# A change to a kernel

A Trainium2 kernel in Tile. Each change is traced through the code before it is run; then its result is given, and at the end why.

## The inputs

From the reference program:

~~~python
D_MODEL = 2048
BATCH = 1
SEQ = 512
DEPTH = 1
CONV_WIDTH = D_MODEL // 2
CONV_KERNEL = 31
ATTN_WIDTH = D_MODEL - CONV_WIDTH
N_HEADS = 16
HEAD_DIM = ATTN_WIDTH // N_HEADS
MIX_WIDTH = CONV_WIDTH + ATTN_WIDTH
DILATED_PATTERNS = ((128, 1), (512, 4), (2048, 16))
SPLITS = (CONV_WIDTH, CONV_WIDTH, CONV_WIDTH, ATTN_WIDTH, ATTN_WIDTH, ATTN_WIDTH, ATTN_WIDTH)
IN_WIDTH = sum(SPLITS)
SPLIT_POINTS = tuple(int(i) for i in np.cumsum(SPLITS)[:-1])
RMS_EPS = 1e-6
LN_EPS = 1e-5
MASK_VALUE = -1e30
kernel_name = "hybrid_conformer_conv_dilated_attn"
_drawn_inputs = setup_inputs
def setup_inputs(seed: int = 0) -> dict:
    key = jax.random.key(seed)
    ks = jax.random.split(key, 13)
    f32 = jnp.float32
    nrm = lambda k, shape, scale: jax.random.normal(k, shape, f32) * scale
    return {
        "x": nrm(ks[0], (BATCH, SEQ, D_MODEL), 1.0),
        "norm_g": 1.0 + nrm(ks[1], (DEPTH, D_MODEL), 0.02),
        "w_in": nrm(ks[2], (DEPTH, D_MODEL, IN_WIDTH), D_MODEL ** -0.5),
        "conv_w": nrm(ks[3], (DEPTH, CONV_KERNEL, CONV_WIDTH), CONV_KERNEL ** -0.5),
        "conv_b": nrm(ks[4], (DEPTH, CONV_WIDTH), 0.01),
        "conv_norm_g": 1.0 + nrm(ks[5], (DEPTH, CONV_WIDTH), 0.02),
        "conv_norm_b": nrm(ks[6], (DEPTH, CONV_WIDTH), 0.01),
        "conv_pw_w": nrm(ks[7], (DEPTH, CONV_WIDTH, CONV_WIDTH), CONV_WIDTH ** -0.5),
        "conv_pw_b": nrm(ks[8], (DEPTH, CONV_WIDTH), 0.01),
        "q_norm_g": 1.0 + nrm(ks[9], (DEPTH, HEAD_DIM), 0.02),
        "k_norm_g": 1.0 + nrm(ks[10], (DEPTH, HEAD_DIM), 0.02),
        "w_out": nrm(ks[11], (DEPTH, MIX_WIDTH, D_MODEL), MIX_WIDTH ** -0.5),
    }
def setup_inputs(seed=0):
    import zlib
    import numpy as np
    out = dict(_drawn_inputs(seed))
    spreads = {}
    factors = {'norm_g': 6.809,
     'conv_b': 36.335,
     'conv_norm_g': 33.959,
     'conv_norm_b': 64.0,
     'conv_pw_b': 52.396,
     'q_norm_g': 8.0,
     'k_norm_g': 8.0}
    for name, (base, spread) in spreads.items():
        noise = np.random.default_rng([zlib.crc32(name.encode()), seed]).standard_normal(out[name].shape)
        drawn = base * np.exp(spread * noise) if base else spread * noise
        out[name] = jnp.asarray(drawn.astype(out[name].dtype))
    for name, factor in factors.items():
        out[name] = (out[name] * factor).astype(out[name].dtype)
    return out
~~~

## The kernel

This version passes the check below.

~~~python
import math
from contextlib import ExitStack
import numpy as np
import concourse.bass as bass
import concourse.tile as tile
from concourse import mybir
from concourse._compat import with_exitstack
F32 = mybir.dt.float32
R32 = mybir.dt.float32r
F16 = mybir.dt.float16
I32 = mybir.dt.int32
AF = mybir.ActivationFunctionType
OP = mybir.AluOpType
AX = mybir.AxisListType
P = 128
S = 512
D = 2048
C = 1024
KC = D // P
NT = S // P
TAPS = 31
DH = 64
KP = 2
WF = 3
SLOTS = 22
LP = 5
WARM = 8
HP_SPLIT = 20
NORM_SLOT = 1
NORM_WAIT = 4
LAG_V = 4
RATES = {"conv": (2.1, 1.25), "att": (1.25, 1.1)}
RMS_EPS = 1e-6
LN_EPS = 1e-5
QK_SHIFT = 10
P_SHIFT = 14
V_SHIFT = 14
KINDS = ["vg"] * 4 + ["q", "k", "v", "bg"] * 2 + ["ag"] * 2
def count_table():
    d = 384 + np.arange(P)[:, None] - np.arange(S)[None, :]
    n = np.zeros(d.shape)
    for window, step in ((128, 1), (512, 4), (2048, 16)):
        n += (d >= 0) & (d <= window) & (d % step == 0)
    return np.where(n > 0, np.log(np.maximum(n, 1.0)), -1e30).astype(np.float32)
@with_exitstack
def layer(ctx: ExitStack, tc: tile.TileContext, xt, w1, w2, w3, g_in, conv_w, conv_b,
          ln_g, ln_b, pw_b, q_g, k_g, table, out):
    nc = tc.nc
    V, A, G, T = nc.vector, nc.scalar, nc.gpsimd, nc.tensor
    pool = lambda name, bufs, **kw: ctx.enter_context(tc.tile_pool(name=name, bufs=bufs, **kw))
    PS = bass.MemoryType.PSUM
    const = pool("const", 1)
    wf_pool = pool("wf", WF)
    wh_pool = pool("wh", 3)
    wl_pool = pool("wl", 3)
    slots = pool("slots", SLOTS)
    tmp = pool("tmp", 4)
    small = pool("small", 4)
    qk_pool = pool("qk", 3)
    v_pool = pool("v", 1)
    att = pool("att", 2)
    lin_ps = pool("lin_ps", LP, space=PS)
    s_ps = pool("s_ps", 7 - LP, space=PS)
    o_ps = pool("o_ps", 1, space=PS)
    def slot(name):
        return slots.tile([P, S], F32, name=name, tag="slot")
    def temp(name, dt=F32, shape=None):
        return tmp.tile(shape or [P, S], dt, name=name, tag="tmp")
    ones = const.tile([P, P], F32, name="ones")
    V.memset(ones, 1.0)
    gcol = const.tile([P, KC], F32, name="gcol")
    nc.scalar.dma_start(gcol, g_in)
    A.activation(small.tile([P, 1], F32, name="warm", bufs=1), ones[:, 0:1], AF.Copy)
    cw = const.tile([P, 8, TAPS], F32, name="cw")
    cb = const.tile([P, 8], F32, name="cb")
    lng = const.tile([P, 8], F32, name="lng")
    lnb = const.tile([P, 8], F32, name="lnb")
    pwb = const.tile([P, 8], F32, name="pwb")
    qg = const.tile([P, DH], F32, name="qg")
    kg = const.tile([P, DH], F32, name="kg")
    tab = const.tile([P, S], F32, name="tab")
    wz = const.tile([P, P], F16, name="wz")
    G.memset(wz, 0.0)
    wps = s_ps.tile([P, S], F32, name="ps_s")
    for _ in range(WARM):
        T.matmul(wps, wz, wz[:, None, :].to_broadcast([P, NT, P]), start=True, stop=True)
    def load_consts():
        for t, src in ((cw, conv_w), (cb, conv_b), (lng, ln_g), (lnb, ln_b), (pwb, pw_b), (tab, table)):
            nc.sync.dma_start(t, src)
        for t, src in ((qg, q_g), (kg, k_g)):
            nc.gpsimd.dma_start(t, src.partition_broadcast(P))
    half = const.tile([P, 1], F32, name="half")
    G.memset(half, -0.5)
    jp = temp("jp", I32, [P, P])
    G.iota(jp, pattern=[[1, P]], base=0, channel_multiplier=-1)
    ident = const.tile([P, P], F16, name="ident")
    V.tensor_scalar(ident, jp, 0.0, None, op0=OP.is_equal)
    gmax = const.tile([P, 1], F32, name="gmax")
    ginv = const.tile([P, 1], F32, name="ginv")
    gp = qg
    sc = const.tile([P, 1], F32, name="sc")
    nsc = const.tile([P, 1], F32, name="nsc")
    def rsqrt(ap):
        G.tensor_tensor(ap, ap, half.to_broadcast(list(ap.shape)), op=OP.pow)
    def pow2_floor(ap):
        V.tensor_scalar(ap, ap, 1e-30, None, op0=OP.max)
        V.tensor_scalar(ap.bitcast(I32), ap.bitcast(I32), 0x7F800000, None, op0=OP.bitwise_and)
    def score_consts():
        V.tensor_mul(gp, qg, kg)
        V.tensor_reduce(gmax, gp, axis=AX.X, op=OP.max, apply_absolute_value=True)
        pow2_floor(gmax)
        V.reciprocal(ginv, gmax)
        V.tensor_scalar(gp, gp, ginv, None, op0=OP.mult)
        f = 2.0 ** (-2 * QK_SHIFT) * DH ** -0.5
        V.tensor_scalar(sc, gmax, f, None, op0=OP.mult)
        V.tensor_scalar(nsc, gmax, -f, None, op0=OP.mult)
        V.tensor_scalar(tab, tab, ginv, 1.0 / f, op0=OP.mult, op1=OP.mult)
    steps = [(w1, g, p, KINDS[g]) for g in range(14) for p in range(KC // KP)]
    steps += [(w2, g, p, "pw") for g in range(2) for p in range(8 // KP)]
    steps += [(w3, g, p, "wo") for g in range(4) for p in range(KC // KP)]
    loaded, parts = {}, {}
    def load(s):
        if s < len(steps):
            w, g, p, _ = steps[s]
            t = wf_pool.tile([P, KP, S], F32, name="wf")
            if s == 0:
                for kk in range(KP):
                    nc.sync.dma_start(t[:, kk, :], w[g, :, kk, :])
            else:
                nc.sync.dma_start(t, w[g, :, p * KP:(p + 1) * KP, :])
            loaded[s] = t
    def split(s):
        if s < len(steps):
            t = loaded.pop(s)
            h = wh_pool.tile([P, KP, S], R32, name="wh")
            l = wl_pool.tile([P, KP, S], R32, name="wl")
            for c in [slice(kk, kk + 1) for kk in range(KP)] if s == 0 else [slice(0, KP)]:
                A.activation(h[:, c, :], t[:, c, :], AF.Copy)
                V.tensor_tensor(l[:, c, :], t[:, c, :], h[:, c, :].bitcast(F32), op=OP.subtract)
            parts[s] = (h, l)
    def split_rows(src, h, l):
        A.activation(h, src, AF.Copy)
        V.tensor_tensor(l, src, h.bitcast(F32), op=OP.subtract)
    big = pool("big", 2 * KC)
    def rows(name):
        return big.tile([P, S], R32, name=name, tag="big")
    hh, hl = [], []
    xacc = slot("xacc")
    xin = {}
    def fetch_x(k):
        if k < KC:
            xin[k] = slot("x")
            nc.sync.dma_start(xin[k], xt[k * P:(k + 1) * P, :])
    def split_x(k):
        if k >= KC:
            return
        x = xin.pop(k)
        h = rows(f"hh{k}")
        l = rows(f"hl{k}")
        g = gcol[:, k:k + 1]
        A.activation(h, x, AF.Copy, scale=g)
        V.scalar_tensor_tensor(l, x, g, h.bitcast(F32), op0=OP.mult, op1=OP.subtract)
        hh.append(h)
        hl.append(l)
        squares.append((k, x))
    squares = []
    def square_x():
        while squares:
            k, x = squares.pop(0)
            if k == 0:
                A.activation(xacc, x, AF.Square)
            else:
                A.activation(x, x, AF.Square)
                G.tensor_tensor(xacc, xacc, x, op=OP.add)
    rstd = const.tile([P, NT], F32, name="rstd")
    rrow = const.tile([P, S], F32, name="rrow")
    def token_rsqrt(acc, n, eps, col, row):
        pt = s_ps.tile([P, S], F32, name="ps_s")
        for t in range(NT):
            T.matmul(pt[:, 2 * t:2 * t + 2], acc[:, t * P:(t + 1) * P], ones[:, 0:2], start=True, stop=True)
        V.tensor_scalar(col, pt[:, 0:2 * NT].rearrange("p (t two) -> p t two", two=2)[:, :, 0], 1.0 / n, eps,
                        op0=OP.mult, op1=OP.add)
        rsqrt(col)
        yield
        ps = s_ps.tile([P, S], F32, name="ps_s")
        diag = temp("diag")
        for t in range(NT):
            V.tensor_scalar(diag[:, t * P:(t + 1) * P], ident, col[:, t:t + 1], None, op0=OP.mult)
        T.matmul(ps, ones, diag, start=True, stop=True)
        A.activation(row, ps, AF.Copy)
    def tri(ps, a, b, first, last):
        (ah, al), (bh, bl) = a, b
        T.matmul(ps, ah, bh, start=first, stop=False)
        T.matmul(ps, ah, bl, start=False, stop=False)
        T.matmul(ps, al, bh, start=False, stop=last)
    u, cv, bg, ag = {}, {}, {}, {}
    qs, ks, vs = {}, {}, {}
    oscale = {}
    glu = {}
    def evac_vg(g, m, ps):
        i = 2 * g + m // 2
        if m % 2 == 0:
            t = slot("u")
            V.tensor_mul(t, ps, rrow)
            u[i] = t
        else:
            t = temp("glu")
            V.tensor_mul(t, ps, rrow)
            A.activation(t, t, AF.Sigmoid)
            V.tensor_mul(u[i], u[i], t)
    def evac_gate(store, base):
        def f(m, ps):
            t = slot("gate")
            V.tensor_mul(t, ps, rrow)
            A.activation(t, t, AF.Silu)
            store[base + m] = t
        return f
    by_head = lambda t: t.rearrange("p (h d) -> p h d", d=DH)
    def evac_qk(half_i, t, ps, is_k):
        r = rstd[:, t:t + 1]
        z = slot("z")
        if is_k:
            V.scalar_tensor_tensor(by_head(z), by_head(ps), r, gp[:, None, :].to_broadcast([P, 8, DH]),
                                   op0=OP.mult, op1=OP.mult)
            sq = temp("sq")
            A.activation(sq, ps, AF.Square, scale=r)
        else:
            A.activation(z, ps, AF.Copy, scale=r)
            sq = None
        return norm_qk(half_i, t, z, sq, is_k)
    def norm_qk(half_i, t, z, sq, is_k):
        if sq is None:
            sq = temp("sq")
            A.activation(sq, z, AF.Square)
        ss = small.tile([P, 8], F32, name="ss")
        V.reduce_sum(ss, by_head(sq), axis=AX.X)
        f = 2.0 ** (-2 * QK_SHIFT)
        G.tensor_scalar(ss, ss, f / DH, f * RMS_EPS, op0=OP.mult, op1=OP.add)
        rsqrt(ss)
        for _ in range(NORM_WAIT):
            yield
        V.tensor_mul(by_head(z), by_head(z), ss[:, :, None].to_broadcast([P, 8, DH]))
        hl_t = temp("qhl", F16, [P, 8, 2 * DH])
        A.activation(hl_t[:, :, 0:DH], by_head(z), AF.Copy)
        V.tensor_tensor(hl_t[:, :, DH:], by_head(z), hl_t[:, :, 0:DH], op=OP.subtract)
        store = ks if is_k else qs
        for b in range(2):
            if t == 0:
                store[half_i, b] = qk_pool.tile([P, 4, S], F16, name="k4" if is_k else "q4")
            nc.sync.dma_start(store[half_i, b][:, :, t * P:(t + 1) * P],
                              hl_t[:, 4 * b:4 * b + 4, :].rearrange("p h d -> p (h d)"), transpose=True)
    vt = {}
    def evac_v(half_i, t, ps):
        r = rstd[:, t:t + 1]
        if t == 0:
            vt["max"] = small.tile([P, NT + 1], F32, name="vmax", bufs=2)
        mx = vt["max"]
        vt[t] = slot("vf")
        A.activation(vt[t], ps, AF.Copy, scale=r)
        V.tensor_reduce(mx[:, t:t + 1], vt[t], axis=AX.X, op=OP.max, apply_absolute_value=True)
        if t == NT - 1:
            V.reduce_max(mx[:, NT:], mx[:, :NT], axis=AX.X)
            top = small.tile([P, 1], F32, name="vtop", bufs=2)
            G.partition_all_reduce(top, mx[:, NT:], P, bass.bass_isa.ReduceOp.max)
            pow2_floor(top)
            inv = small.tile([P, 1], F32, name="vinv", bufs=2)
            V.reciprocal(inv, top)
            V.tensor_scalar(inv, inv, 2.0 ** V_SHIFT, None, op0=OP.mult)
            osc = small.tile([P, 1], F32, name="osc", bufs=2)
            V.tensor_scalar(osc, top, 2.0 ** (-V_SHIFT - P_SHIFT), None, op0=OP.mult)
            oscale[half_i] = osc
            v2 = v_pool.tile([P, NT, 8, 2 * DH], F16, name="v2")
            vs[half_i] = v2
            for i in range(NT):
                v3 = vt[i].rearrange("p (h d) -> p h d", d=DH)
                A.activation(v2[:, i, :, :DH], v3, AF.Copy, scale=inv)
                V.scalar_tensor_tensor(v2[:, i, :, DH:], v3, inv, v2[:, i, :, :DH], op0=OP.mult, op1=OP.subtract)
    def conv():
        for i0 in range(0, 8, 2):
            while i0 + 1 not in u:
                yield False
            for i in (i0, i0 + 1):
                cv[i] = slot("cv")
                V.tensor_scalar(cv[i], u[i], cw[:, i, TAPS - 1:TAPS], cb[:, i:i + 1], op0=OP.mult, op1=OP.add)
            yield True
            for j in range(TAPS - 2, -1, -1):
                d = TAPS - 1 - j
                for i in (i0, i0 + 1):
                    V.scalar_tensor_tensor(cv[i][:, d:], u[i][:, :S - d], cw[:, i, j:j + 1], cv[i][:, d:],
                                           op0=OP.mult, op1=OP.add)
                yield True
        acc = slot("lnacc")
        V.tensor_add(acc, cv[0], cv[1])
        for i in range(2, 8):
            V.tensor_add(acc, acc, cv[i])
            if i % 2:
                yield True
        mean = s_ps.tile([P, S], F32, name="ps_s")
        T.matmul(mean, ones, acc, start=True, stop=True)
        yield True
        acc2 = slot("lnacc2")
        mean_sb = temp("mean")
        A.activation(mean_sb, mean, AF.Copy, scale=1.0 / C)
        for i in range(8):
            V.tensor_sub(cv[i], cv[i], mean_sb)
            if i == 0:
                A.activation(acc2, cv[i], AF.Square)
            else:
                sq = temp("lnsq")
                A.activation(sq, cv[i], AF.Square)
                V.tensor_add(acc2, acc2, sq)
            yield True
        col = small.tile([P, NT], F32, name="lncol")
        for _ in token_rsqrt(acc2, C, LN_EPS, col, acc):
            yield True
        yield True
        for i in range(8):
            V.tensor_mul(cv[i], cv[i], acc)
            A.activation(cv[i], cv[i], AF.Silu, scale=lng[:, i:i + 1], bias=lnb[:, i:i + 1])
            yield True
    pair, swapped, turned, outs = {}, {}, {}, {}
    def qk_of(hd):
        hf, h8 = divmod(hd, 8)
        return qs[hf, h8 // 4][:, h8 % 4, :], ks[hf, h8 // 4][:, h8 % 4, :]
    def swap_keys(hd):
        k = qk_of(hd)[1]
        kb = swapped[hd] = att.tile([P, S], F16, name="kb")
        V.tensor_copy(kb[0:DH], k[DH:P])
        V.tensor_copy(kb[DH:P], k[0:DH])
    def scores(hd, i):
        q, k = qk_of(hd)
        w = P * (i + 1)
        ps = s_ps.tile([P, S], F32, name="ps_s")
        T.matmul(ps[:, :w], q[:, i * P:w], k[:, :w], start=True, stop=False)
        T.matmul(ps[:, :w], q[:, i * P:w], swapped[hd][:, :w], start=False, stop=True)
        x = att.tile([P, S], F32, name="sx")
        st = small.tile([P, 4], F32, name="st", bufs=8)
        V.tensor_tensor_reduce(x[:, :w], ps[:, :w], tab[:, S - w:], scale=1.0, scalar=-3e38, op0=OP.add,
                               op1=OP.max, accum_out=st[:, 0:1])
        V.tensor_scalar(st[:, 1:2], st[:, 0:1], nsc, None, op0=OP.mult)
        A.activation(x[:, :w], x[:, :w], AF.Exp, scale=sc, bias=st[:, 1:2], accum_out=st[:, 2:3])
        V.tensor_scalar(st[:, 2:3], st[:, 2:3], 2.0 ** -P_SHIFT, None, op0=OP.mult)
        V.reciprocal(st[:, 3:4], st[:, 2:3])
        hl_p = att.tile([P, 2 * w], F16, name=f"hl{i}", bufs=1)
        hi, lo = hl_p[:, :w], hl_p[:, w:]
        A.activation(hi, x[:, :w], AF.Copy, scale=st[:, 3:4])
        V.scalar_tensor_tensor(lo, x[:, :w], st[:, 3:4], hi, op0=OP.mult, op1=OP.subtract)
        pt = turned[hd, i] = att.tile([P, 2 * (i + 1), P], F16, name=f"pt{i}", bufs=1)
        nc.sync.dma_start(pt, hl_p, transpose=True)
    def values(hd, i):
        hf, h8 = divmod(hd, 8)
        if i == 0:
            outs[hd] = o_ps.tile([P, S], F32, name="ps_o")
        po, pt, v2 = outs[hd], turned.pop((hd, i)), vs[hf]
        for j in range(i + 1):
            for part in range(2):
                T.matmul(po[:, i * P:(i + 1) * P], v2[:, j, h8, :], pt[:, part * (i + 1) + j, :],
                         start=(j == 0 and part == 0), stop=(j == i and part == 1))
        if i < NT - 1:
            return
        a, b = (0, DH) if h8 % 2 == 0 else (DH, 0)
        if h8 % 2 == 0:
            pair["t"] = temp("opair")
        t2 = pair["t"]
        ot = temp("ot")
        A.activation(ot[a:a + DH], po[b:b + DH], AF.Copy)
        V.tensor_add(t2[a:a + DH], po[a:a + DH], ot[a:a + DH])
        if h8 % 2:
            y = bg[hd // 2]
            V.scalar_tensor_tensor(y, t2, oscale[hf], y, op0=OP.mult, op1=OP.mult)
    def attention(hf):
        tiles = [(8 * hf + h, i) for h in range(8) for i in range(NT)]
        swap_keys(8 * hf)
        for n in range(len(tiles) + LAG_V):
            if n >= LAG_V:
                values(*tiles[n - LAG_V])
            if n < len(tiles):
                hd, i = tiles[n]
                scores(hd, i)
                if i == 2 and hd % 8 < 7:
                    swap_keys(hd + 1)
            yield True
    queues = {"conv": [], "att": []}
    credit = {"conv": 0.0, "att": 0.0}
    def run(queue):
        while queues[queue]:
            ok = next(queues[queue][0], None)
            if ok is not None:
                return ok
            queues[queue].pop(0)
        return False
    def plan(s):
        acts = []
        for name in ("conv", "att"):
            if not queues[name]:
                credit[name] = 0.0
                continue
            both = queues["conv"] and queues["att"]
            credit[name] += RATES[name][1 if both else 0]
            while credit[name] >= 1:
                acts.append(name)
                credit[name] -= 1
        at = [[] for _ in range(4)]
        for n, a in enumerate(acts):
            at[n * 4 // len(acts)].append(a)
        at[NORM_SLOT].append("norm")
        return at
    rms = []
    norms, active = [], []
    def run_norms():
        if norms:
            active.append(norms.pop(0))
        for n in list(active):
            if next(n, n) is n:
                active.remove(n)
    groups = {}
    yh, yl, uh, ul = {}, {}, {}, {}
    def matmuls(s):
        acts = plan(s)
        w, g, p, kind = steps[s]
        wh, wl = parts.pop(s)
        last_p = {"pw": 8, "wo": KC}.get(kind, KC) // KP - 1
        if p == 0:
            groups[kind, g] = [lin_ps.tile([P, S], F32, name="ps_l") for _ in range(4)]
        banks = groups[kind, g]
        token_major = kind in ("q", "k", "v")
        for m in range(4):
            ms = slice(m * P, (m + 1) * P)
            for kk in range(KP):
                k = p * KP + kk
                first, last = k == 0, p == last_p and kk == KP - 1
                wt = (wh[:, kk, :], wl[:, kk, :])
                if token_major:
                    tri(banks[m], (hh[k][:, ms], hl[k][:, ms]), wt, first, last)
                else:
                    act = {"pw": (uh, ul), "wo": (yh, yl)}.get(kind, (hh, hl))
                    tri(banks[m], (wt[0][:, ms], wt[1][:, ms]), (act[0][k], act[1][k]), first, last)
            if m == 0 and s == 6:
                rms.append(token_rsqrt(xacc, D, RMS_EPS, rstd, rrow))
                next(rms[0])
            if m == 0 and s == 7:
                for _ in rms[0]:
                    pass
                score_consts()
            if p == last_p:
                evac(kind, g, m, banks[m])
            for a in acts[m]:
                run_norms() if a == "norm" else run(a)
    def evac(kind, g, m, ps):
        if kind == "vg":
            evac_vg(g, m, ps)
        elif kind == "bg":
            evac_gate(bg, 4 * int(g >= 8))(m, ps)
        elif kind == "ag":
            evac_gate(ag, 4 * (g - 12))(m, ps)
        elif kind in "qk":
            norms.append(evac_qk(int(g >= 8), m, ps, kind == "k"))
        elif kind == "v":
            evac_v(int(g >= 8), m, ps)
        elif kind == "pw":
            i = 4 * g + m
            t = temp("ya")
            V.scalar_tensor_tensor(t, ps, pwb[:, i:i + 1], ag[i], op0=OP.add, op1=OP.mult)
            yh[i] = rows(f"yh{i}")
            yl[i] = rows(f"yl{i}")
            split_rows(t, yh[i], yl[i])
        else:
            i = 4 * g + m
            t = temp("res")
            nc.sync.dma_start(t, xt[i * P:(i + 1) * P, :])
            cuts = (0, S) if i < KC - 1 else (0, S // 2, S)
            for a, b in zip(cuts, cuts[1:]):
                V.tensor_add(t[:, a:b], t[:, a:b], ps[:, a:b])
                (nc.scalar if a else nc.sync).dma_start(out[i * P:(i + 1) * P, a:b], t[:, a:b])
    fetch_x(0)
    load(0)
    for k in range(1, 4):
        fetch_x(k)
    split_x(0)
    split(0)
    load(1)
    split_x(1)
    for s in range(2, WF + 1):
        load(s)
    split(1)
    for s, (w, g, p, kind) in enumerate(steps):
        if s < 8:
            fetch_x(2 * s + 4)
            fetch_x(2 * s + 5)
        load(s + 1 + WF)
        if s < 8:
            split_x(2 * s + 2)
            split_x(2 * s + 3)
        with tc.high_priority(HP_SPLIT):
            split(s + 2)
        if s < 8:
            square_x()
            if s == 2:
                load_consts()
        if kind == "pw" and g == 0 and p == 0:
            for i in range(8):
                uh[i] = rows(f"uh{i}")
                ul[i] = rows(f"ul{i}")
                split_rows(cv[i], uh[i], ul[i])
        if kind == "wo" and g == 0 and p == 0:
            while run("conv") or run("att"):
                pass
            for i in range(8):
                yh[8 + i] = rows(f"yh{8 + i}")
                yl[8 + i] = rows(f"yl{8 + i}")
                split_rows(bg[i], yh[8 + i], yl[8 + i])
        matmuls(s)
        if (kind, p) == ("vg", 7) and g == 0:
            queues["conv"].append(conv())
        if (kind, p) == ("v", 7):
            queues["att"].append(attention(int(g >= 8)))
_INS = ["xt", "w1", "w2", "w3", "g_in", "conv_w", "conv_b", "ln_g", "ln_b", "pw_b", "q_g", "k_g", "table"]
def kernel(x, norm_g, w_in, conv_w, conv_b, conv_norm_g, conv_norm_b, conv_pw_w, conv_pw_b,
           q_norm_g, k_norm_g, w_out):
    import concourse.bacc as bacc
    from concourse.bass_utils import run_bass_kernel_spmd
    c = np.ascontiguousarray
    cols = lambda v, n: c(np.asarray(v).reshape(n, P).T)
    wi = np.asarray(w_in)[0]
    seg = [wi[:, i * C:(i + 1) * C] for i in range(7)]
    val, glu, a_gate, q, k, v, b_gate = seg
    lo, hi = slice(0, S), slice(S, C)
    order = []
    for g in range(4):
        a, b = slice(256 * g, 256 * g + P), slice(256 * g + P, 256 * g + 256)
        order.append(np.concatenate([val[:, a], glu[:, a], val[:, b], glu[:, b]], axis=1))
    order += [q[:, lo], k[:, lo], v[:, lo], b_gate[:, lo], q[:, hi], k[:, hi], v[:, hi], b_gate[:, hi],
              a_gate[:, lo], a_gate[:, hi]]
    tiled = lambda ws: c(np.stack([w.reshape(-1, P, S).transpose(1, 0, 2) for w in ws]))
    halves = lambda w, n: [w[:, i * S:(i + 1) * S] for i in range(n)]
    arrays = {
        "xt": c(np.asarray(x)[0].T),
        "w1": tiled(order),
        "w2": tiled(halves(np.asarray(conv_pw_w)[0], 2)),
        "w3": tiled(halves(np.asarray(w_out)[0], 4)),
        "g_in": cols(norm_g, KC),
        "conv_w": c(np.asarray(conv_w)[0].reshape(TAPS, 8, P).transpose(2, 1, 0)),
        "conv_b": cols(conv_b, 8),
        "ln_g": cols(conv_norm_g, 8),
        "ln_b": cols(conv_norm_b, 8),
        "pw_b": cols(conv_pw_b, 8),
        "q_g": c(np.asarray(q_norm_g)[0]),
        "k_g": c(np.asarray(k_norm_g)[0]),
        "table": count_table(),
    }
    nc = bacc.Bacc("TRN2", target_bir_lowering=False, num_devices=1)
    args = [nc.dram_tensor(f"{n}_dram", arrays[n].shape, F32, kind="ExternalInput").ap() for n in _INS]
    args.append(nc.dram_tensor("out_dram", (D, S), F32, kind="ExternalOutput").ap())
    with tile.TileContext(nc) as tc:
        layer(tc, *args)
    r = run_bass_kernel_spmd(nc, [{f"{n}_dram": arrays[n] for n in _INS}], core_ids=[0])
    return c(np.asarray(r.results[0]["out_dram"]).T)[None]
~~~

## The check

Each version is built for the chip and then run in the instruction-level simulator with its race detector on. The run must end, and the outputs must be finite and agree with the reference within bounds. A version can fail by a data race, a semaphore race, a deadlock, NaN or inf, wrong values, a read of memory that it has not written, or a refusal by the build. The simulator fills memory that was never written with NaN and refuses most reads of bytes that still belong to an earlier tile. Tile gives a tile its slot at its first write; tiles of one tag take their slots in the order in which the code first writes them, while other ready work may be reordered; a deadlock over slots is found when the kernel is built. The race detector takes semaphore waits and drains, with what follows from them, as order. Queue order serves between TensorE's matmuls and transposes, except in the row-tile case below; on another engine it does not order a compute instruction's write after an earlier compute instruction's read, whatever the distance. It also counts as data races, when nothing orders them, two engines on one PSUM bank and 32-partition quadrant, reads included; two matmuls from different row tiles of one tiling mode into one bank and quadrant; and two Pool instructions in which different Q7 cores both read or both write the same 16 partitions, the cores being counted from each operand's start partition. A wait on an engine's compute instruction covers its earlier compute instructions. Most reads of SBUF or PSUM bytes last written under another tensor's name are refused, padding included.

## Change 1, to the kernel above

~~~diff
--- before.py
+++ after.py
@@ -8,6 +8,7 @@
 F32 = mybir.dt.float32
 R32 = mybir.dt.float32r
 F16 = mybir.dt.float16
+BF16 = mybir.dt.bfloat16
 I32 = mybir.dt.int32
 AF = mybir.ActivationFunctionType
 OP = mybir.AluOpType
@@ -21,21 +22,29 @@
 TAPS = 31
 DH = 64
 KP = 2
-WF = 3
-SLOTS = 22
+RING = 11
+LL = 12
+LS = 10
+FIRST = 2
+SLOTS = 38
 LP = 5
 WARM = 8
 HP_SPLIT = 20
 NORM_SLOT = 1
 NORM_WAIT = 4
 LAG_V = 4
-RATES = {"conv": (2.1, 1.25), "att": (1.25, 1.1)}
+RATES = {"conv": (2.0, 1.5), "att": (1.3, 0.65)}
 RMS_EPS = 1e-6
 LN_EPS = 1e-5
 QK_SHIFT = 10
 P_SHIFT = 14
 V_SHIFT = 14
-KINDS = ["vg"] * 4 + ["q", "k", "v", "bg"] * 2 + ["ag"] * 2
+X_SHIFT = 9
+TOP = 2.0 ** 15
+GROUPS = [("vg", 0), ("vg", 1), ("vg", 2), ("vg", 3), ("q", 0), ("k", 0), ("v", 0), ("q", 1), ("k", 1), ("v", 1),
+          ("ag", 0), ("ag", 1), ("pw", 0), ("pw", 1), ("bg", 0), ("bg", 1)]
+GROUPS += [("wa", g) for g in range(4)] + [("wb", g) for g in range(4)]
+IN_W1 = [g for g in GROUPS if g[0] in ("vg", "q", "k", "v", "ag", "bg")]
 def count_table():
     d = 384 + np.arange(P)[:, None] - np.arange(S)[None, :]
     n = np.zeros(d.shape)
@@ -50,20 +59,20 @@
     pool = lambda name, bufs, **kw: ctx.enter_context(tc.tile_pool(name=name, bufs=bufs, **kw))
     PS = bass.MemoryType.PSUM
     const = pool("const", 1)
-    wf_pool = pool("wf", WF)
-    wh_pool = pool("wh", 3)
-    wl_pool = pool("wl", 3)
+    wf_pool = pool("wf", RING)
+    part_pool = pool("parts", 5)
     slots = pool("slots", SLOTS)
     tmp = pool("tmp", 4)
     small = pool("small", 4)
-    qk_pool = pool("qk", 3)
-    v_pool = pool("v", 1)
+    wide = pool("wide", 8)
     att = pool("att", 2)
     lin_ps = pool("lin_ps", LP, space=PS)
     s_ps = pool("s_ps", 7 - LP, space=PS)
     o_ps = pool("o_ps", 1, space=PS)
     def slot(name):
         return slots.tile([P, S], F32, name=name, tag="slot")
+    def wide_tile(name, shape, dt):
+        return wide.tile(shape, dt, name=name, tag="wide")
     def temp(name, dt=F32, shape=None):
         return tmp.tile(shape or [P, S], dt, name=name, tag="tmp")
     ones = const.tile([P, P], F32, name="ones")
@@ -115,13 +124,69 @@
         V.tensor_scalar(sc, gmax, f, None, op0=OP.mult)
         V.tensor_scalar(nsc, gmax, -f, None, op0=OP.mult)
         V.tensor_scalar(tab, tab, ginv, 1.0 / f, op0=OP.mult, op1=OP.mult)
-    steps = [(w1, g, p, KINDS[g]) for g in range(14) for p in range(KC // KP)]
-    steps += [(w2, g, p, "pw") for g in range(2) for p in range(8 // KP)]
-    steps += [(w3, g, p, "wo") for g in range(4) for p in range(KC // KP)]
+    junk = const.tile([P, KP * S], BF16, name="junk")
+    def row_squares(src, acc, n):
+        A.activation(junk[:, :n], src, AF.Square, accum_out=acc)
+    def bound_scale(name, bound):
+        top = small.tile([P, 1], F32, name="top")
+        G.partition_all_reduce(top, bound, P, bass.bass_isa.ReduceOp.max)
+        scale = small.tile([P, 1], F32, name=f"{name}s")
+        inv = small.tile([P, 1], F32, name=f"{name}i")
+        V.tensor_scalar(top, top, 1e-30, None, op0=OP.max)
+        V.reciprocal(scale, top)
+        V.tensor_scalar(scale, scale, TOP, None, op0=OP.mult)
+        pow2_floor(scale)
+        V.reciprocal(inv, scale)
+        return scale, inv
+    def square_scale(name, sums):
+        top = small.tile([P, 1], F32, name="top2")
+        V.reduce_max(top, sums, axis=AX.X)
+        G.partition_all_reduce(top, top, P, bass.bass_isa.ReduceOp.max)
+        G.tensor_scalar(top, top, 1e-30, None, op0=OP.max)
+        rsqrt(top)
+        scale = small.tile([P, 1], F32, name=f"{name}s")
+        inv = small.tile([P, 1], F32, name=f"{name}i")
+        V.tensor_scalar(scale, top, TOP, None, op0=OP.mult)
+        pow2_floor(scale)
+        V.reciprocal(inv, scale)
+        return scale, inv
+    gs = const.tile([P, KC], F32, name="gs")
+    xinv = const.tile([P, 1], F32, name="xinv")
+    def x_consts():
+        top = small.tile([P, 1], F32, name="gtop")
+        V.tensor_reduce(top, gcol, axis=AX.X, op=OP.max, apply_absolute_value=True)
+        G.partition_all_reduce(top, top, P, bass.bass_isa.ReduceOp.max)
+        pow2_floor(top)
+        V.tensor_scalar(xinv, top, 2.0 ** -X_SHIFT, None, op0=OP.mult)
+        inv = small.tile([P, 1], F32, name="ginvx")
+        V.reciprocal(inv, xinv)
+        V.tensor_scalar(gs, gcol, inv, None, op0=OP.mult)
+    uscale = {}
+    def u_consts():
+        a, b = (small.tile([P, 1], F32, name=n) for n in ("lmax", "bmax"))
+        V.tensor_reduce(a, lng, axis=AX.X, op=OP.max, apply_absolute_value=True)
+        V.tensor_reduce(b, lnb, axis=AX.X, op=OP.max, apply_absolute_value=True)
+        V.scalar_tensor_tensor(a, a, 33.0, b, op0=OP.mult, op1=OP.add)
+        uscale["s"], uscale["i"] = bound_scale("u", a)
+    steps = []
+    for kind, g in GROUPS:
+        if kind == "pw":
+            steps += [(w2, g, p, kind, g) for p in range(8 // KP)]
+        elif kind in ("wa", "wb"):
+            steps += [(w3, g, p + (4 if kind == "wb" else 0), kind, g) for p in range(4)]
+        else:
+            steps += [(w1, IN_W1.index((kind, g)), p, kind, g) for p in range(KC // KP)]
+    pieces = {}
+    for s, (_, _, _, kind, g) in enumerate(steps):
+        pieces.setdefault((kind, g), []).append(s)
     loaded, parts = {}, {}
-    def load(s):
+    sums, wscale = {}, {}
+    n_loaded = [0]
+    def load():
+        s = n_loaded[0]
+        n_loaded[0] += 1
         if s < len(steps):
-            w, g, p, _ = steps[s]
+            w, g, p = steps[s][:3]
             t = wf_pool.tile([P, KP, S], F32, name="wf")
             if s == 0:
                 for kk in range(KP):
@@ -129,21 +194,41 @@
             else:
                 nc.sync.dma_start(t, w[g, :, p * KP:(p + 1) * KP, :])
             loaded[s] = t
+    def exact(s):
+        return steps[s][3:] in GROUPS[:FIRST]
+    def measure(s):
+        if s >= len(steps) or exact(s):
+            return
+        group = steps[s][3:]
+        mine = pieces[group]
+        j = mine.index(s)
+        if j == 0:
+            sums[group] = small.tile([P, len(mine)], F32, name="wsum")
+        row_squares(loaded[s].rearrange("p k n -> p (k n)"), sums[group][:, j:j + 1], KP * S)
+        if s == mine[-1]:
+            wscale[group] = square_scale("w", sums.pop(group))
     def split(s):
-        if s < len(steps):
-            t = loaded.pop(s)
-            h = wh_pool.tile([P, KP, S], R32, name="wh")
-            l = wl_pool.tile([P, KP, S], R32, name="wl")
+        if s >= len(steps):
+            return
+        t = loaded.pop(s)
+        if exact(s):
+            h = part_pool.tile([P, KP, S], R32, name="wh", tag="part")
+            l = part_pool.tile([P, KP, S], R32, name="wl", tag="part")
             for c in [slice(kk, kk + 1) for kk in range(KP)] if s == 0 else [slice(0, KP)]:
                 A.activation(h[:, c, :], t[:, c, :], AF.Copy)
                 V.tensor_tensor(l[:, c, :], t[:, c, :], h[:, c, :].bitcast(F32), op=OP.subtract)
             parts[s] = (h, l)
-    def split_rows(src, h, l):
-        A.activation(h, src, AF.Copy)
-        V.tensor_tensor(l, src, h.bitcast(F32), op=OP.subtract)
-    big = pool("big", 2 * KC)
-    def rows(name):
-        return big.tile([P, S], R32, name=name, tag="big")
+        else:
+            hl_w = part_pool.tile([P, 2, KP, S], F16, name="w16", tag="part")
+            scale = wscale[steps[s][3:]][0]
+            A.activation(hl_w[:, 0], t, AF.Copy, scale=scale)
+            V.scalar_tensor_tensor(hl_w[:, 1], t, scale, hl_w[:, 0], op0=OP.mult, op1=OP.subtract)
+            parts[s] = (hl_w[:, 0], hl_w[:, 1])
+    def split16(src, scale, name):
+        t = slots.tile([P, 2, S], F16, name=name, tag="slot")
+        A.activation(t[:, 0, :], src, AF.Copy, scale=scale)
+        V.scalar_tensor_tensor(t[:, 1, :], src, scale, t[:, 0, :], op0=OP.mult, op1=OP.subtract)
+        return t[:, 0, :], t[:, 1, :]
     hh, hl = [], []
     xacc = slot("xacc")
     xin = {}
@@ -155,23 +240,36 @@
         if k >= KC:
             return
         x = xin.pop(k)
-        h = rows(f"hh{k}")
-        l = rows(f"hl{k}")
+        if k % 2:
+            t = wide_tile("xr", [P, 2, S], R32)
+            h, l = t[:, 0, :], t[:, 1, :]
+        else:
+            h, l = (slots.tile([P, S], R32, name=n, tag="slot") for n in ("hh", "hl"))
         g = gcol[:, k:k + 1]
         A.activation(h, x, AF.Copy, scale=g)
         V.scalar_tensor_tensor(l, x, g, h.bitcast(F32), op0=OP.mult, op1=OP.subtract)
         hh.append(h)
         hl.append(l)
         squares.append((k, x))
-    squares = []
+    squares, xraw, x16 = [], {}, {}
     def square_x():
         while squares:
             k, x = squares.pop(0)
+            xraw[k] = x
             if k == 0:
                 A.activation(xacc, x, AF.Square)
             else:
-                A.activation(x, x, AF.Square)
-                G.tensor_tensor(xacc, xacc, x, op=OP.add)
+                t = temp("xsq")
+                A.activation(t, x, AF.Square)
+                G.tensor_tensor(xacc, xacc, t, op=OP.add)
+    def norm_x(k):
+        if k < KC:
+            t = temp("xn")
+            V.scalar_tensor_tensor(t, xraw.pop(k), gs[:, k:k + 1], rrow, op0=OP.mult, op1=OP.mult)
+            n = slots.tile([P, 2, S], F16, name="x16", tag="slot")
+            A.activation(n[:, 0, :], t, AF.Copy)
+            V.tensor_tensor(n[:, 1, :], t, n[:, 0, :], op=OP.subtract)
+            x16[k] = (n[:, 0, :], n[:, 1, :])
     rstd = const.tile([P, NT], F32, name="rstd")
     rrow = const.tile([P, S], F32, name="rrow")
     def token_rsqrt(acc, n, eps, col, row):
@@ -197,27 +295,36 @@
     qs, ks, vs = {}, {}, {}
     oscale = {}
     glu = {}
+    escale = {}
+    def evac_scale(group):
+        if group not in escale:
+            other = {"pw": uscale.get("i"), "wa": yscale.get("a"), "wb": yscale.get("b")}.get(group[0], xinv)
+            e = escale[group] = small.tile([P, 1], F32, name="esc")
+            V.tensor_tensor(e, wscale[group][1], other, op=OP.mult)
+        return escale[group]
     def evac_vg(g, m, ps):
         i = 2 * g + m // 2
         if m % 2 == 0:
-            t = slot("u")
-            V.tensor_mul(t, ps, rrow)
-            u[i] = t
+            t = glu[i] = temp("glu")
+            if g < FIRST:
+                V.tensor_mul(t, ps, rrow)
+                A.activation(t, t, AF.Sigmoid)
+            else:
+                A.activation(t, ps, AF.Sigmoid, scale=evac_scale(("vg", g)))
         else:
-            t = temp("glu")
-            V.tensor_mul(t, ps, rrow)
-            A.activation(t, t, AF.Sigmoid)
-            V.tensor_mul(u[i], u[i], t)
-    def evac_gate(store, base):
-        def f(m, ps):
-            t = slot("gate")
-            V.tensor_mul(t, ps, rrow)
-            A.activation(t, t, AF.Silu)
-            store[base + m] = t
-        return f
+            t = u[i] = slot("u")
+            if g < FIRST:
+                V.tensor_mul(t, ps, rrow)
+                V.tensor_mul(t, t, glu.pop(i))
+            else:
+                V.scalar_tensor_tensor(t, ps, evac_scale(("vg", g)), glu.pop(i), op0=OP.mult, op1=OP.mult)
+    def evac_gate(store, group, m, ps):
+        t = slot("gate")
+        A.activation(t, ps, AF.Silu, scale=evac_scale(group))
+        store[4 * group[1] + m] = t
     by_head = lambda t: t.rearrange("p (h d) -> p h d", d=DH)
     def evac_qk(half_i, t, ps, is_k):
-        r = rstd[:, t:t + 1]
+        r = evac_scale(("k" if is_k else "q", half_i))
         z = slot("z")
         if is_k:
             V.scalar_tensor_tensor(by_head(z), by_head(ps), r, gp[:, None, :].to_broadcast([P, 8, DH]),
@@ -246,12 +353,12 @@
         store = ks if is_k else qs
         for b in range(2):
             if t == 0:
-                store[half_i, b] = qk_pool.tile([P, 4, S], F16, name="k4" if is_k else "q4")
+                store[half_i, b] = wide_tile("k4" if is_k else "q4", [P, 4, S], F16)
             nc.sync.dma_start(store[half_i, b][:, :, t * P:(t + 1) * P],
                               hl_t[:, 4 * b:4 * b + 4, :].rearrange("p h d -> p (h d)"), transpose=True)
     vt = {}
     def evac_v(half_i, t, ps):
-        r = rstd[:, t:t + 1]
+        r = evac_scale(("v", half_i))
         if t == 0:
             vt["max"] = small.tile([P, NT + 1], F32, name="vmax", bufs=2)
         mx = vt["max"]
@@ -269,12 +376,12 @@
             osc = small.tile([P, 1], F32, name="osc", bufs=2)
             V.tensor_scalar(osc, top, 2.0 ** (-V_SHIFT - P_SHIFT), None, op0=OP.mult)
             oscale[half_i] = osc
-            v2 = v_pool.tile([P, NT, 8, 2 * DH], F16, name="v2")
-            vs[half_i] = v2
+            v2 = vs[half_i] = [wide_tile("v2", [P, 2, 8, 2 * DH], F16) for _ in range(NT // 2)]
             for i in range(NT):
                 v3 = vt[i].rearrange("p (h d) -> p h d", d=DH)
-                A.activation(v2[:, i, :, :DH], v3, AF.Copy, scale=inv)
-                V.scalar_tensor_tensor(v2[:, i, :, DH:], v3, inv, v2[:, i, :, :DH], op0=OP.mult, op1=OP.subtract)
+                to = v2[i // 2][:, i % 2]
+                A.activation(to[:, :, :DH], v3, AF.Copy, scale=inv)
+                V.scalar_tensor_tensor(to[:, :, DH:], v3, inv, to[:, :, :DH], op0=OP.mult, op1=OP.subtract)
     def conv():
         for i0 in range(0, 8, 2):
             while i0 + 1 not in u:
@@ -319,6 +426,25 @@
             A.activation(cv[i], cv[i], AF.Silu, scale=lng[:, i:i + 1], bias=lnb[:, i:i + 1])
             yield True
     pair, swapped, turned, outs = {}, {}, {}, {}
+    ob, ysum, yscale = {}, {}, {}
+    yf = {"a": {}, "b": {}}
+    y16, u16 = {}, {}
+    def put_y(part, i, y):
+        if part not in ysum:
+            ysum[part] = small.tile([P, 8], F32, name=f"ysum{part}", bufs=1)
+        row_squares(y, ysum[part][:, i:i + 1], S)
+        yf[part][i] = y
+        if len(yf[part]) == 8:
+            s8 = small.tile([P, 1], F32, name=f"y8{part}", bufs=1)
+            V.reduce_max(s8, ysum[part], axis=AX.X)
+            yscale[part + "s"], yscale[part] = square_scale(f"y{part}", s8)
+            for k in range(8):
+                y16[k + (8 if part == "b" else 0)] = split16(yf[part].pop(k), yscale[part + "s"], "y16")
+    def gate_o(i):
+        if i in ob and i in bg:
+            y = bg.pop(i)
+            V.scalar_tensor_tensor(y, ob.pop(i), oscale[i // 4], y, op0=OP.mult, op1=OP.mult)
+            put_y("b", i, y)
     def qk_of(hd):
         hf, h8 = divmod(hd, 8)
         return qs[hf, h8 // 4][:, h8 % 4, :], ks[hf, h8 // 4][:, h8 % 4, :]
@@ -354,20 +480,20 @@
         po, pt, v2 = outs[hd], turned.pop((hd, i)), vs[hf]
         for j in range(i + 1):
             for part in range(2):
-                T.matmul(po[:, i * P:(i + 1) * P], v2[:, j, h8, :], pt[:, part * (i + 1) + j, :],
+                T.matmul(po[:, i * P:(i + 1) * P], v2[j // 2][:, j % 2, h8, :], pt[:, part * (i + 1) + j, :],
                          start=(j == 0 and part == 0), stop=(j == i and part == 1))
         if i < NT - 1:
             return
         a, b = (0, DH) if h8 % 2 == 0 else (DH, 0)
         if h8 % 2 == 0:
-            pair["t"] = temp("opair")
+            pair["t"] = slot("opair")
         t2 = pair["t"]
         ot = temp("ot")
         A.activation(ot[a:a + DH], po[b:b + DH], AF.Copy)
         V.tensor_add(t2[a:a + DH], po[a:a + DH], ot[a:a + DH])
         if h8 % 2:
-            y = bg[hd // 2]
-            V.scalar_tensor_tensor(y, t2, oscale[hf], y, op0=OP.mult, op1=OP.mult)
+            ob[hd // 2] = t2
+            gate_o(hd // 2)
     def attention(hf):
         tiles = [(8 * hf + h, i) for h in range(8) for i in range(NT)]
         swap_keys(8 * hf)
@@ -413,107 +539,121 @@
         for n in list(active):
             if next(n, n) is n:
                 active.remove(n)
-    groups = {}
-    yh, yl, uh, ul = {}, {}, {}, {}
+    groups, res, ready = {}, {}, []
     def matmuls(s):
         acts = plan(s)
-        w, g, p, kind = steps[s]
-        wh, wl = parts.pop(s)
-        last_p = {"pw": 8, "wo": KC}.get(kind, KC) // KP - 1
-        if p == 0:
-            groups[kind, g] = [lin_ps.tile([P, S], F32, name="ps_l") for _ in range(4)]
-        banks = groups[kind, g]
-        token_major = kind in ("q", "k", "v")
+        kind, g = group = steps[s][3:]
+        j = pieces[group].index(s)
+        wt = parts.pop(s)
+        last_j = len(pieces[group]) - 1
+        if j == 0:
+            groups[group] = [lin_ps.tile([P, S], F32, name="ps_l") for _ in range(4)]
+        banks = groups[group]
         for m in range(4):
             ms = slice(m * P, (m + 1) * P)
             for kk in range(KP):
-                k = p * KP + kk
-                first, last = k == 0, p == last_p and kk == KP - 1
-                wt = (wh[:, kk, :], wl[:, kk, :])
-                if token_major:
-                    tri(banks[m], (hh[k][:, ms], hl[k][:, ms]), wt, first, last)
+                k = j * KP + kk
+                first, last = k == 0, j == last_j and kk == KP - 1
+                if kind == "pw":
+                    act = u16[k]
+                elif kind in ("wa", "wb"):
+                    act = y16[k + (8 if kind == "wb" else 0)]
                 else:
-                    act = {"pw": (uh, ul), "wo": (yh, yl)}.get(kind, (hh, hl))
-                    tri(banks[m], (wt[0][:, ms], wt[1][:, ms]), (act[0][k], act[1][k]), first, last)
-            if m == 0 and s == 6:
+                    act = (hh[k], hl[k]) if exact(s) else x16[k]
+                if kind in ("q", "k", "v"):
+                    tri(banks[m], (act[0][:, ms], act[1][:, ms]), (wt[0][:, kk, :], wt[1][:, kk, :]), first, last)
+                else:
+                    tri(banks[m], (wt[0][:, kk, ms], wt[1][:, kk, ms]), act, first, last)
+            if (s, m) == (6, 3):
                 rms.append(token_rsqrt(xacc, D, RMS_EPS, rstd, rrow))
                 next(rms[0])
-            if m == 0 and s == 7:
+            if (s, m) == (7, 1):
                 for _ in rms[0]:
                     pass
                 score_consts()
-            if p == last_p:
-                evac(kind, g, m, banks[m])
+                x_consts()
+                u_consts()
+            if j == last_j:
+                ready.append((group, m, banks[m]))
+                while ready and (s, m) != (7, 0):
+                    evac(*ready.pop(0))
             for a in acts[m]:
                 run_norms() if a == "norm" else run(a)
-    def evac(kind, g, m, ps):
+    def evac(group, m, ps):
+        kind, g = group
+        i = 4 * g + m
         if kind == "vg":
             evac_vg(g, m, ps)
         elif kind == "bg":
-            evac_gate(bg, 4 * int(g >= 8))(m, ps)
+            evac_gate(bg, group, m, ps)
+            gate_o(i)
         elif kind == "ag":
-            evac_gate(ag, 4 * (g - 12))(m, ps)
+            evac_gate(ag, group, m, ps)
         elif kind in "qk":
-            norms.append(evac_qk(int(g >= 8), m, ps, kind == "k"))
+            norms.append(evac_qk(g, m, ps, kind == "k"))
         elif kind == "v":
-            evac_v(int(g >= 8), m, ps)
+            evac_v(g, m, ps)
         elif kind == "pw":
-            i = 4 * g + m
             t = temp("ya")
-            V.scalar_tensor_tensor(t, ps, pwb[:, i:i + 1], ag[i], op0=OP.add, op1=OP.mult)
-            yh[i] = rows(f"yh{i}")
-            yl[i] = rows(f"yl{i}")
-            split_rows(t, yh[i], yl[i])
+            A.activation(t, ps, AF.Identity, scale=evac_scale(group), bias=pwb[:, i:i + 1])
+            y = ag.pop(i)
+            V.tensor_mul(y, y, t)
+            put_y("a", i, y)
+        elif kind == "wa":
+            t = res[i] = slot("res")
+            nc.sync.dma_start(t, xt[i * P:(i + 1) * P, :])
+            V.scalar_tensor_tensor(t, ps, evac_scale(group), t, op0=OP.mult, op1=OP.add)
         else:
-            i = 4 * g + m
-            t = temp("res")
-            nc.sync.dma_start(t, xt[i * P:(i + 1) * P, :])
+            t = res.pop(i)
+            e = evac_scale(group)
             cuts = (0, S) if i < KC - 1 else (0, S // 2, S)
             for a, b in zip(cuts, cuts[1:]):
-                V.tensor_add(t[:, a:b], t[:, a:b], ps[:, a:b])
+                V.scalar_tensor_tensor(t[:, a:b], ps[:, a:b], e, t[:, a:b], op0=OP.mult, op1=OP.add)
                 (nc.scalar if a else nc.sync).dma_start(out[i * P:(i + 1) * P, a:b], t[:, a:b])
     fetch_x(0)
-    load(0)
+    load()
     for k in range(1, 4):
         fetch_x(k)
     split_x(0)
     split(0)
-    load(1)
+    load()
     split_x(1)
-    for s in range(2, WF + 1):
-        load(s)
+    while n_loaded[0] < 4:
+        load()
     split(1)
-    for s, (w, g, p, kind) in enumerate(steps):
+    for s in range(len(steps)):
+        kind, g = group = steps[s][3:]
         if s < 8:
             fetch_x(2 * s + 4)
             fetch_x(2 * s + 5)
-        load(s + 1 + WF)
+        while n_loaded[0] <= min(s + LL, 2 * s + 5):
+            load()
         if s < 8:
             split_x(2 * s + 2)
             split_x(2 * s + 3)
         with tc.high_priority(HP_SPLIT):
             split(s + 2)
+        measure(s + LS)
         if s < 8:
             square_x()
             if s == 2:
                 load_consts()
-        if kind == "pw" and g == 0 and p == 0:
-            for i in range(8):
-                uh[i] = rows(f"uh{i}")
-                ul[i] = rows(f"ul{i}")
-                split_rows(cv[i], uh[i], ul[i])
-        if kind == "wo" and g == 0 and p == 0:
-            while run("conv") or run("att"):
+        elif s < 16:
+            norm_x(2 * s - 16)
+            norm_x(2 * s - 15)
+        if group == ("pw", 0) and 0 not in u16:
+            while run("conv"):
                 pass
             for i in range(8):
-                yh[8 + i] = rows(f"yh{8 + i}")
-                yl[8 + i] = rows(f"yl{8 + i}")
-                split_rows(bg[i], yh[8 + i], yl[8 + i])
+                u16[i] = split16(cv[i], uscale["s"], "u16")
+        if group == ("wb", 0):
+            while run("att"):
+                pass
         matmuls(s)
-        if (kind, p) == ("vg", 7) and g == 0:
+        if s == 7:
             queues["conv"].append(conv())
-        if (kind, p) == ("v", 7):
-            queues["att"].append(attention(int(g >= 8)))
+        if kind == "v" and s == pieces[group][-1]:
+            queues["att"].append(attention(g))
 _INS = ["xt", "w1", "w2", "w3", "g_in", "conv_w", "conv_b", "ln_g", "ln_b", "pw_b", "q_g", "k_g", "table"]
 def kernel(x, norm_g, w_in, conv_w, conv_b, conv_norm_g, conv_norm_b, conv_pw_w, conv_pw_b,
            q_norm_g, k_norm_g, w_out):
@@ -528,9 +668,9 @@
     order = []
     for g in range(4):
         a, b = slice(256 * g, 256 * g + P), slice(256 * g + P, 256 * g + 256)
-        order.append(np.concatenate([val[:, a], glu[:, a], val[:, b], glu[:, b]], axis=1))
-    order += [q[:, lo], k[:, lo], v[:, lo], b_gate[:, lo], q[:, hi], k[:, hi], v[:, hi], b_gate[:, hi],
-              a_gate[:, lo], a_gate[:, hi]]
+        order.append(np.concatenate([glu[:, a], val[:, a], glu[:, b], val[:, b]], axis=1))
+    of = {"q": q, "k": k, "v": v, "ag": a_gate, "bg": b_gate}
+    order += [of[kind][:, (lo, hi)[g]] for kind, g in IN_W1 if kind != "vg"]
     tiled = lambda ws: c(np.stack([w.reshape(-1, P, S).transpose(1, 0, 2) for w in ws]))
     halves = lambda w, n: [w[:, i * S:(i + 1) * S] for i in range(n)]
     arrays = {
~~~

### Trace

1. Hunks in order.
   - BF16 is added; `RING`=11, `SLOTS`=38, new `RATES`, and a `GROUPS` order that splits the output projection into `wa` and `wb`.
   - Pools: `wf` 11, `parts` 5, `slots` 38, `wide` 8; `wh`, `wl`, `qk`, `v` and `big` go.
   - `junk`, `row_squares`, `bound_scale`, `square_scale`, `x_consts` and `u_consts` are new.
   - `load`, `measure` and `split`: fp16 weight pairs after two exact groups.
   - `split_x`, `square_x`, `norm_x`: `x` is kept raw, then normalised into `x16`.
   - The evacuations use `evac_scale`; q4, k4 and v2 move to `wide`.
   - `put_y` and `gate_o`: attention output waits in `ob` for its gate.
   - `matmuls`, the main loop and the host column order follow.

2. Does SBUF hold it? wf 11×4096=45056; parts 5×4096=20480; slots 38×2048=77824; tmp 8192; wide 8×4096=32768; att 16384 (kb 2048, sx 4096, hl 5120, pt 5120). Sum 200704.
   const: ones 512, gcol 64, cw 992, four 32s, qg and kg 512, tab 2048, wz 256, half 32, ident 256, four scalars 128, junk 2048, gs 64, xinv 32, rstd 32, rrow 2048 = 9152.
   small, in 32-byte tiles: warm 1, ss 4, v-tags 8, lncol 4, st 8, ten scale tags 40, gtop and ginvx 8, lmax and bmax 8, wsum 4, esc 4, ysum and y8 4 = 93, or 2976.
   The total is 212832 against 224−16 KiB = 212992, the figure the Trainium skill gives on its SBUF page as about 208 KiB. It just fits. PSUM stays 5+2+1.

3. Are weights loaded and scaled before use? `while n_loaded[0] <= min(s + LL, 2 * s + 5)` has loaded through 17 at s=6, when `measure(16)` runs. At s=13 `measure(23)` makes vg2's scale, and s=14 `split(16)` reads it. For a four-step group the scale comes earlier still. Unsplit pieces at step s are s+2..s+12, eleven, equal to `RING`. At s=151 both functions return on `s >= len(steps)`. Closed.

4. Can five `part` slots serve exact pieces of two tiles each? Pieces s, s+1 and s+2 want six. The low half of s+2 waits for `matmuls(s)`, which needs nothing from s+2; it is a delay, not a cycle. Scale tags: at most three 4-step groups hold `ws`/`wi` before the oldest evacuates, with four slots.

5. Rms order: `square_x` at s=6 includes k=15, then (6,3) starts the sum. At (7,0) the bank goes on `ready`; at (7,1) `rrow`, `xinv` and `uscale` are written before both evacuations. `load_consts` at s=2 wrote `lng` and `lnb`. `norm_x` runs at s=8..15 and `x16` is first read at s=16. Closed by those positions.

6. Slots early: xacc, 16 x and 16 even hh/hl make 33. By s=15: hh/hl 16, x16 16 (each replaces an x already read into `t`), u0, u1, cv0, cv1, u2, u3 = 38. It is exactly full, then sixteen go with vg1's last matmuls.

7. `wide`: eight xr go by s=15. Half 0 takes six and q4 of half 1 takes two, so eight. k4 of half 1 must wait for q4 and k4 of half 0's first four heads, last read by `scores(3,3)`. Does that score depend on the waiting tiles?
   att runs 0.65 per step from s=56, so item 15 comes at s=80. The four `qhl` temporaries come at s=75, 76, 77 and 78, and hold tmp slots until their transposes. Conv has made 96 calls by s=55; a pair costs 1+30=31 calls, so taps end at call 124, `mean` is call 129 (s=77), and the PSUM tile `pt` of its `token_rsqrt` is call 137 (s=83).
   So tmp fills with three qhl and mean. Later `lnsq` tiles wait, but `pt`, which needs them, is first written after `scores(3,3)` in the code. The ps_s tag therefore does not hold that score. `ot` of head 1 was at s=74; `ot` of head 2 may wait, yet `pt3` is freed by the value matmuls, not by `ot`. The score runs, two wide slots free, and k4 proceeds. No cycle.

8. v2 of half 1 (s=79) waits for two more: q4 and k4 of heads 4..7, freed by `scores(7,3)`, item 31, at s=97. Until then four vf slots stay. At s=95: x16 16, cv 8, vf 4, opairs 3, ag 8 = 39, one more than 38. The eighth gate waits, and behind it u16 and the fourth opair. Does `scores(7,3)` need any of those? It needs pt3 back from `values(6,3)`, whose matmuls need `o_ps` after head 5, which adds into the existing opair 2. Head 6's evacuation may wait without stopping it. So both v2 are written, the four vf go, the gate gets its slot, and the count returns to 35. A stall, not a deadlock.

9. Later: u16 and y16 each need one slot above the tile they replace; about 37 at pw. During wa: 16 res, y16 8 and 8 gated rows = 32. `while run("att")` empties attention before wb, so y16[8..15] exist.

10. Values. Square scale: a row's root sum of squares bounds each entry, and `TOP`=2^15 stays below fp16's maximum; low parts keep the residual. `x16` is at most roughly 2·6·512. LayerNorm's bound 33·|g|+|b| exceeds sqrt(1024)·|g|+|b|. `evac_scale` multiplies both inverse powers of two; q, k and v no longer need rstd since `norm_x` applied rrow. The host puts glu before val, and `evac_vg` reads even m as glu. `wb` loads p+4 and reads `y16[k + 8]`. Agreement holds.

11. Legality. New PSUM inputs go only to ScalarE and VectorE, one per VectorE instruction, as the Trainium skill's PSUM page requires. Pool sees SBUF only. `junk` is bf16 but its sum `accum_out` is fp32, and nobody reads junk. The in-place `partition_all_reduce(top, top, ...)` is new; its inner instructions are not printed, so its behaviour is left open. `AF.Identity` with [P,1] scale and bias matches ACTIVATE.

12. Weighing: no certain fault was found. The tight places are the SBUF total, the in-place reduce, and the slot stalls of steps 7 and 8, where a cycle would be a deadlock. The riskiest new access is v2 of half 1 in `wide`, closed by `scores(7,3)` needing no blocked tile. The forecast is a pass, with deadlock as the likeliest alternative.

Verdict before the run: it passes the check (chance of passing: 70 in 100).

### Result

The version passed the check. It also gave the right result on a Trainium2 chip.

## Why change 1 passed

A near version read memory that it had not written, or went out of bounds:

~~~text
RuntimeError: Attempt to read data for sbuf tensor rrow_128 (id: 30) accessed memory that's uninitialized
~~~

From that version to this one:

~~~diff
--- before.py
+++ after.py
@@ -540,5 +540,5 @@
             if next(n, n) is n:
                 active.remove(n)
-    groups, res = {}, {}
+    groups, res, ready = {}, {}, []
     def matmuls(s):
         acts = plan(s)
@@ -565,8 +565,8 @@
                 else:
                     tri(banks[m], (wt[0][:, kk, ms], wt[1][:, kk, ms]), act, first, last)
-            if s == 7 and m == 0:
+            if (s, m) == (6, 3):
                 rms.append(token_rsqrt(xacc, D, RMS_EPS, rstd, rrow))
                 next(rms[0])
-            if s == 7 and m == 2:
+            if (s, m) == (7, 1):
                 for _ in rms[0]:
                     pass
@@ -575,5 +575,7 @@
                 u_consts()
             if j == last_j:
-                evac(group, m, banks[m])
+                ready.append((group, m, banks[m]))
+                while ready and (s, m) != (7, 0):
+                    evac(*ready.pop(0))
             for a in acts[m]:
                 run_norms() if a == "norm" else run(a)
~~~

The easiest place to break is the end of the first group. Its last step is s=7, and `evac_vg` for an exact group executes `V.tensor_mul(t, ps, rrow)`. `rrow` is written once, by `A.activation(row, ps, AF.Copy)` at the end of `token_rsqrt`, so that activation must stand earlier in the code than the first multiply.

The near version started the generator at `if s == 7 and m == 0:`, but the first half writes only `rstd`. It called `evac(group, m, banks[m])` at once for m=0 and m=1, and finished the generator only at `if s == 7 and m == 2:`. Two multiplies thus preceded the write. The message names `rrow_128` as uninitialized; the m=0 multiply is the likely reader.

Here the generator starts at `(6, 3)`, after `square_x` has added k=15, and finishes at `(7, 1)`. `while ready and (s, m) != (7, 0):` keeps bank 0 waiting until then, so both evacuations follow the write. The rule, from the message and the check's text, is that a compute read such as this VectorE multiply may not read never-written bytes; Tile's dependency tracking cannot make a read wait for a write that the code issues later.

The trace in hindsight. Step 6 is false in its count for s=15. In vg1, `hh[k]` and `hl[k]` are last read in `matmuls(8 + k // 2)`, so their slots go pair by pair from s=8. By s=15 only the pair of k=14 is left, which makes 2+16+6 = 24 slots and not 38, and sixteen do not go at once. The error is on the safe side. Step 5 decided the case: it follows bank 0 onto `ready` and places `rrow` before both evacuations, exactly where the near version fails. Step 12 ranks the `wide` slots as the riskier access, while the run at hand shows the `rrow` order as a place that did break.

The recounts agree: 212832 bytes of about 208 KiB, eleven unsplit pieces, item 15 at s=80, item 31 at s=97, and 39 slots wanted at s=95 with 38 present.

The pass settles the doubts left open: the build found room, no slot cycle arose in steps 7 and 8, and the in-place `partition_all_reduce` of step 11 gave right values in the simulator. The result on the chip is stated separately.

To carry over. When a change moves the computation of a shared scale row or defers evacuations, list each evacuation in code order and check that the row's write is issued before the first of them, counting what a generator has written at each yield.
